# A change to a kernel

A Trainium2 kernel in raw Bass. Each change is traced through the code before it is run; then its result is given, and at the end why.

## The inputs

From the reference program:

~~~python
D_MODEL = 1024
BATCH = 1
SEQ = 512
DEPTH = 2
HEAD_DIM = 64
H_A = 8
KV_RANK = 128
H_IDX = 8
D_IDX = 64
TOPK_MAX = 256
H_B = 8
Q_BLOCK = 128
N_BUCKETS = 32
T5_MAX_DIST = 128
G_C = 8
CHUNK = 128
C_WIDTH = G_C * HEAD_DIM
G_D = 8
D_WIDTH = G_D * HEAD_DIM
CONV_W = 3
D_FF = 2816
N_EVEN = (DEPTH + 1) // 2
N_ODD = DEPTH // 2
ALPHA = (2.0 * DEPTH) ** 0.25
BETA = (8.0 * DEPTH) ** -0.25
LN_EPS = 1e-5
EVEN_WIDTHS = (H_A * HEAD_DIM, KV_RANK, H_IDX * D_IDX, D_IDX, H_IDX,
               H_B * HEAD_DIM, H_B * HEAD_DIM, H_B * HEAD_DIM, H_B)
ODD_WIDTHS = (C_WIDTH, C_WIDTH, D_WIDTH, D_WIDTH, D_WIDTH)
EVEN_PROJ = sum(EVEN_WIDTHS)
ODD_PROJ = sum(ODD_WIDTHS)
EVEN_MIX = H_A * HEAD_DIM + H_B * HEAD_DIM
ODD_MIX = C_WIDTH + D_WIDTH
DEPTH_2 = 1
CTX_LEN = 256
GRID_W = 64
ATT_HEADS = 8
ATT_KV_HEADS = 2
ATT_GROUP = ATT_HEADS // ATT_KV_HEADS
ATT_HEAD_DIM = 64
ATT_WIDTH = ATT_HEADS * ATT_HEAD_DIM
ATT_KV_WIDTH = ATT_KV_HEADS * ATT_HEAD_DIM
ROPE_THETA = 10000.0
def setup_inputs(seed=0):
    out = dict(first_inputs(seed))
    for name, value in second_inputs(seed + 1).items():
        if name != "x":
            out[name + "_2"] = value
    return out
def setup_inputs(seed=0):
    import zlib
    import numpy as np
    out = dict(_drawn_inputs(seed))
    spreads = {}
    factors = {'rel_bias': 3.224,
     'od_sgu_g': 8.0,
     'od_sgu_b': 3.558,
     'ctx_2': 6.271,
     'c_ctx_2': 2.825,
     'b_mod_2': 2.71,
     'g_norm1_2': 8.0,
     'g_q_2': 8.0,
     'g_k_2': 8.0,
     'lb_raw_2': 8.0,
     'g_hg_2': 8.0,
     'g_norm2_2': 8.0,
     'g_final_2': 2.732}
    for name, (base, spread) in spreads.items():
        noise = np.random.default_rng([zlib.crc32(name.encode()), seed]).standard_normal(out[name].shape)
        drawn = base * np.exp(spread * noise) if base else spread * noise
        out[name] = __import__('jax').numpy.asarray(drawn.astype(out[name].dtype))
    for name, factor in factors.items():
        out[name] = (out[name] * factor).astype(out[name].dtype)
    return out
~~~

## The kernel

This version passes the check below. Parts that the changes do not touch are left out, as marked.

~~~python
import math
from contextlib import ExitStack
import concourse.bass as bass
import numpy as np
from concourse import mybir
F32 = mybir.dt.float32
F32R = mybir.dt.float32r
U8 = mybir.dt.uint8
ALU = mybir.AluOpType
ACT = mybir.ActivationFunctionType
AX = mybir.AxisListType
P = 128
D = 1024
KD = D // P
T = 512
NB = T // P
LC = 256
HEADS, HD = 8, 64
D_IDX = 64
# ... lines 20 to 23 left out
ALPHA = (2.0 * 2) ** 0.25
# ... lines 25 to 39 left out
RAW, SPLIT = 4, 2
CHUNK = 11 * P
class Weights:
    def __init__(self, signals, dram, kt, before):
        self.dram, self.n, self.kt, self.cols = dram, dram.shape[0], kt, kt * P
        self.before, self.next, self.order = before, None, None
        self.loaded, self.high, self.low, self.used = signals
        self.c0 = before.c0 + before.n if before else 0
        self.l0 = [before.l0[s] + len(range(s, before.n, RAW)) if before else 0 for s in range(RAW)]
        self.freed = [before.c0 + max(range(s, before.n, SPLIT)) + 1 if before else 0 for s in range(SPLIT)]
class Steps:
    def __init__(self, sem):
        self.sem, self.n = sem, 0
# ... lines 53 to 56 left out
def build(nc, A, out):
    with ExitStack() as ctx:
        def sem(name):
            return ctx.enter_context(nc.semaphore(name))
# ... lines 61 to 77 left out
        xT = keep("xT", [P, KD, T])
# ... lines 79 to 81 left out
        mean_of = keep("mean_of", [P, P])
        cols = keep("cols", [P, A["cols"].shape[1]])
        modT = keep("modT", [P, 48, 2])
# ... lines 85 to 87 left out
        psum = ctx.enter_context(nc.psum_tensor("psum", [P, 8 * T], F32))
        bank = [psum[:, b * T:(b + 1) * T] for b in range(8)]
        signals = ([sem(f"w_loaded{s}") for s in range(RAW)], sem("w_high"), sem("w_low"), sem("w_used"))
        W, before = {}, None
# ... lines 92 to 128 left out
        def chunks(eng, n, body, first=0):
# ... lines 130 to 138 left out
        def tiles(eng, n, body, first=0):
            full = n // RAW
# ... lines 141 to 151 left out
        def products(pe, w, slot, right, acc, k0=0, first=True, last=True):
# ... lines 153 to 155 left out
        x_ready = sem("x_ready")
        X = (xH, xL)
        acc_free = [sem("acc_free0"), sem("acc_free1")]
# ... lines 159 to 163 left out
        class Stage(Part):
            def __init__(self, w, right, per=1, x_base=None, emptied_by=None):
                self.w, self.right, self.per, self.x_base = w, right, per, x_base
                self.f0 = list(freed)
                nt = w.n // per
                for b in range(2):
                    freed[b] += len(range(b, nt, 2))
# ... lines 171 to 175 left out
            def bank_of(self, j):
                return (j // self.per) % 2
            def free_at(self, i, j):
                return i * (RAW // self.per // 2) + (self.f0[self.bank_of(j)] + j // self.per // 2 + 1)
            def emptied(self, ins, j):
                ins.then_inc(acc_free[self.bank_of(j)], 1)
            def finished(self, eng, i, j):
                eng.wait_ge(self.w.used, i * RAW + (self.w.c0 + j + 1))
# ... lines 184 to 224 left out
            def high(self, act, i, j, ahead):
                if ahead:
                    split_high(act, self.w, i, j + SPLIT)
                elif self.follow:
                    split_high(act, self.follow.w, 0, i * RAW + j + SPLIT - self.w.n)
            def low(self, dve, i, j, ahead):
                if ahead:
                    split_low(dve, self.w, i, j + SPLIT)
                elif self.follow:
                    split_low(dve, self.follow.w, 0, i * RAW + j + SPLIT - self.w.n)
        class Project(Stage):
            def __init__(self, w, hT, x_base):
                super().__init__(w, X, 1, x_base)
                self.hT = hT
# ... lines 239 to 248 left out
        at = ARENA
        hT, at = sb("ev_hT", [P, EV_N, T], at=at)
        near, at = sb("near_bias", [P, HEADS, 2 * P], at=at)
        far, at = sb("far_bias", [P, HEADS], at=at)
        w_uk, at = sb("w_uk", [P, 4, P], at=at)
        w_uv, at = sb("w_uv", [P, HEADS, HD], at=at)
        c_tm, at = sb("c_tm", [P, NB, P], at=at)
        v_tm, at = sb("v_tm", [P, NB, HEADS * HD], at=at)
        wtm, at = sb("wtm", [P, NB, HEADS], at=at)
        fq8, at = sb("fq8", [P, NB, HEADS], at=at)
        cumf, at = sb("cumf", [HEADS, T], at=at)
        causal, at = sb("causal", [P, P], at=at)
        ncum8, at = sb("ncum8", [P, HEADS, T], at=at)
        top8, at = sb("top8", [P, 8], at=at)
# ... lines 263 to 266 left out
        pTa, at = sb("pTa", [P, NB, 4, P], at=at)
        pTb, at = sb("pTb", [P, 2, NB, P], at=at)
        Xa_at = at
        Xa, at = sb("addend", [P, 3, T], at=at)
# ... lines 271 to 336 left out
        with nc.Block() as block:
# ... lines 338 to 365 left out
            def _(pool):
# ... lines 367 to 377 left out
                for u, (kind, i, h) in enumerate(units):
# ... lines 379 to 381 left out
                    X = Xa[:, u % 3, :]
# ... lines 383 to 402 left out
            def _(act):
# ... lines 404 to 430 left out
                def relu(n):
# ... lines 432 to 436 left out
                    nc.scalar.activation(rbuf[:, n % 2, 0:n_w], bank[2 + n % 3][:, 0:n_w], ACT.Relu,
                                         scale=float(D_IDX) ** -0.5).then_inc(a["relu"], 1)
# ... lines 439 to 442 left out
                for c in range(GROUP_FROM):
# ... lines 444 to 452 left out
                    if c in TURN_TILES:
                        n = turn_order.index(c)
                        if n:
                            act.wait_ge(a["turned"], n + 1)
                            src = bank[7][:, :].rearrange("p (s c) -> p s c", s=NB)
                            dst = c_tm[:, :, :] if n == 1 else v_tm[:, :, (n - 2) * P:(n - 1) * P]
# ... lines 459 to 471 left out
                def prob_out(u):
                    kind, i, h = units[u]
                    if kind == "b":
                        dst = pTb[:, u % 2, 0:i + 1, :]
                        if u >= 2:
                            act.wait_ge(a["pv_b"], u - 1)
                    else:
                        g = h // 4
                        dst = pT_a[g][:, 0:i + 1, h % 4, :]
# ... lines 481 to 487 left out
                def step(s):
# ... lines 489 to 496 left out
                    if s >= 13 and (s - 13) % 8 == 0 and (s - 13) // 8 < HEADS // 2:
# ... lines 498 to 501 left out
                        dst = o_b[:, m, :] if m < 2 else xH[:, 4 + m, :]
# ... lines 503 to 532 left out
            def _(dve):
# ... lines 534 to 543 left out
                def add_score(n):
# ... lines 545 to 547 left out
                    if h == 0:
                        ins = nc.vector.tensor_scalar(S, r, wtm[:, i, 0:1], None, ALU.mult)
                    else:
                        dve.wait_ge(a["score"], n)
                        ins = nc.vector.scalar_tensor_tensor(S, r, wtm[:, i, h:h + 1], S, ALU.mult, ALU.add)
                    ins.then_inc(a["score"], 1)
                left = {i: rounds_of for i in range(1, NB)}
                def select(i, number):
                    S = scores[i][:, :]
# ... lines 557 to 600 left out
                def step(s):
# ... lines 602 to 605 left out
                    if s < len(units):
                        kind, i, h = units[s]
# ... lines 608 to 612 left out
                        nc.vector.tensor_tensor_reduce(
                            out=tl[:, s % RING, 0:n], in0=logits_bank(s)[:, 0:n], in1=Xa[:, s % 3, 0:n],
                            scale=-1.0 if kind == "a" else -float(HD) ** -0.5, scalar=3.0e38, op0=ALU.add, op1=ALU.min,
# ... lines 616 to 650 left out
            def _(pe):
# ... lines 652 to 699 left out
                def logits(u):
                    kind, i, h = units[u]
# ... lines 702 to 777 left out
                def part(c, ks):
                    b = c % 2
                    if ks[0] == 0:
                        pe.wait_ge(acc_free[b], ev.f0[b] + c // 2 + 1)
                        pe.wait_ge(w.low, w.c0 + c + 1)
# ... lines 783 to 803 left out
        hidH, at = sb("hidH", [P, NFF, T], F32R, at=HID)
        hidL, at = sb("hidL", [P, NFF, T], F32R, at=at)
        scratch = at - 9 * T * 4
        sq, at_s = sb("sq", [P, 2, T], at=scratch)
        rstd, at_s = sb("rstd", [P, T], at=at_s)
        yt, at_s = sb("y", [P, 3, T], at=at_s)
        ht, at_s = sb("h", [P, 3, T], at=at_s)
        zsum, at = sb("zsum", [P, T], at=at)
        ab, at = sb("gate_value", [P, 2, T], at=at)
        hid, at = sb("hid", [P, T], at=at)
# ... lines 814 to 816 left out
        csil, at = sb("c_silu", [P, D], at=MOD)
        cctx, at = sb("cctx_silu", [P, D], at=at)
        mod_raw, at = sb("mod_raw", [P, 2, D], at=at)
        mod_part, at = sb("mod_part", [P, RAW, 2], at=at)
# ... lines 821 to 824 left out
        class Modulation:
# ... lines 826 to 852 left out
            def row_sums(self, s, silu, column):
                return nc.vector.tensor_tensor_reduce(out=mod_product, in0=mod_raw[:, s, :], in1=silu[:, :], scale=1.0, scalar=0.0,
                                                      op0=ALU.mult, op1=ALU.add, accum_out=column)
# ... lines 856 to 876 left out
            def finish(self, dve):
                bm = A["place"]["b_mod"]
                dve.wait_ge(mod_kept, self.loops + self.both // RAW + 1)
                for v, n in enumerate((mod_n, mod_ctx)):
                    nc.vector.tensor_tensor(modT[:, 0:n, v], modT[:, 0:n, v], cols[:, bm:bm + n], ALU.add).then_inc(mod_evac, 1)
                dve.wait_ge(mod_evac, 2)
                for n, (scale, v, g) in enumerate(((8, 0, "g1"), (32, 0, "g2"), (8, 1, "g1"))):
                    g0 = A["place"][g]
                    nc.vector.scalar_tensor_tensor(gmod[:, n, :], modT[:, scale:scale + KD, v], 1.0, cols[:, g0:g0 + KD],
                                                   ALU.add, ALU.mult).then_inc(mod_evac, 1)
        s_zsum = sem("z_summed")
        s_out = sem("stored")
        nm = {n: sem("norm_" + n) for n in ("off", "sq", "zsq", "mean", "mean_sq", "var", "xc", "sum", "rstd", "y", "affine", "high")}
        count = dict.fromkeys([*nm, "zsum", "tap", "conv", "silu", "hid", "hid_hi", "hid_lo", "warm"], 0)
        ff = {n: sem("ffn_" + n) for n in ("tap", "conv", "silu", "hid", "hid_hi", "hid_lo")}
        def load_table(function):
            n, e = take("warm", 1), A["place"]["eps"]
            nc.scalar.activation(warm[:, n:n + 1], cols[:, e:e + 1], function)
        def take(name, n):
            count[name] += n
            return count[name] - n
        zsq, tile_sq = hid, ab
        class Residual(Stage):
            def __init__(self, w, right, per, gate=None, hidden=None, x_base=None, mods=None):
# ... lines 901 to 908 stand in the diff
            def written(self, eng, t):
                i, r = t
# ... lines 911 to 918 stand in the diff
                chunks(eng, self.w.n, body, RAW)
            def gpsimd(self, pool):
                if self.mods:
                    self.mods.load_both(pool)
            def after_chunk(self, pe, j):
                if j == 2 and self.gate is None:
                    pe.wait_ge(acc_free[0], self.f0[0] + 2)
                    nc.tensor.matmul(bank[6][:, :], mean_of[:, :], xT[:, 0, :], start=True, stop=True).then_inc(nm["mean"], 1)
            def tensor(self, pe):
                if self.x_base is not None:
                    self.first_chunks(pe)
                else:
                    for j in range(RAW):
                        self.chunk(pe, 0, j)
                        self.after_chunk(pe, j)
                tiles(pe, self.w.n, lambda i, j: self.chunk(pe, i, j), RAW)
            def square(self, act, i, r):
                nt = RAW // self.per
                self.written(act, (i, r))
                if not (isinstance(i, int) and i * nt + r < 2):
                    act.wait_ge(nm["zsq"], i * nt + (self.c["zsq"] + r))
# ... lines 940 to 954 stand in the diff
                    dve.wait_ge(ff["hid_lo"], self.hidden)
                if self.gate is None:
# ... lines 957 to 1047 stand in the diff
                e, r = A["place"]["eps"] + self.eps, rstd[:, 0:self.n]
# ... lines 1049 to 1057 stand in the diff
                act.wait_ge(nm["rstd"], self.at("rstd", 0))
                nc.scalar.activation(r, r, ACT.Exp, scale=-0.5).then_inc(nm["rstd"], 1)
# ... lines 1060 to 1083 stand in the diff
                            y = self.x[:, t, :]
                            nc.vector.scalar_tensor_tensor(y, y, self.gain(t), rstd[:, :], ALU.mult, ALU.mult).then_inc(nm["y"], 1)
                            continue
                        if self.kind == "ln":
# ... lines 1088 to 1110 stand in the diff
                super().__init__(w, X, 1, x_base)
                self.taps, self.mods = taps, mods
                conv = taps is not None
                self.c = {n: take(n, m) for n, m in (("tap", 2 * NFF * conv), ("conv", 2 * NFF * conv), ("silu", NFF * conv),
                                                     ("hid", NFF * conv), ("hid_hi", NFF), ("hid_lo", NFF))}
                self.done = self.c["hid_lo"] + NFF
# ... lines 1117 to 1120 left out
            def scalar(self, act):
                load_table(ACT.Silu)
                self.first_high(act)
                def tile(i, j, ahead):
                    gate, value = ab[:, 0, :], ab[:, 1, :]
                    if self.taps is None:
                        if j % 2 == 0:
                            self.finished(act, i, j)
                            self.emptied(nc.scalar.activation(gate, bank[0][:, :], ACT.Silu), j)
                    else:
                        if j % 2:
                            act.wait_ge(acc_free[0], self.free_at(i, j - 1) + 1)
                            nc.scalar.activation(gate, gate, ACT.Silu).then_inc(ff["silu"], 1)
                        self.finished(act, i, j)
                        nc.scalar.activation(value if j % 2 else gate, bank[j % 2][:, :], ACT.Copy,
                                             scale=self.tap(i, j, 2)).then_inc(ff["tap"], 1)
                    self.high(act, i, j, ahead)
                    if j % 2:
                        if self.taps is None:
                            act.wait_ge(acc_free[1], self.free_at(i, j) + 1)
# ... lines 1141 to 1151 left out
            def vector(self, dve):
                self.first_low(dve)
                def tile(i, j, ahead):
                    b = j % 2
                    if self.taps is not None:
                        acc, y = bank[b], ab[:, b, :]
                        dve.wait_ge(ff["tap"], i * RAW + (self.c["tap"] + j + 1))
                        nc.vector.scalar_tensor_tensor(y[:, 1:T], acc[:, 0:T - 1], self.tap(i, j, 1), y[:, 1:T],
                                                       ALU.mult, ALU.add).then_inc(ff["conv"], 1)
# ... lines 1161 to 1163 left out
                    if b:
                        if self.taps is None:
                            dve.wait_ge(acc_free[0], self.free_at(i, j - 1) + 1)
# ... lines 1167 to 1169 left out
                        else:
                            dve.wait_ge(ff["silu"], self.pair("silu", i, j))
                            dve.wait_ge(acc_free[1], self.free_at(i, j) + 1)
# ... lines 1173 to 1191 left out
        class Store(Part):
            def __init__(self, norm):
                self.norm = norm
# ... lines 1195 to 1200 left out
        def param(name, n=1):
            return lambda t: col[:, A["place"][name] + t, :]
# ... lines 1203 to 1232 left out
        csq, at = sb("ctx_square", [P, 2, LC], at=place_c)
        czsq, at = sb("ctx_square_sum", [P, LC], at=at)
        crstd, at = sb("ctx_rstd", [P, LC], at=at)
        cy, at = sb("ctx_y", [P, 2, LC], at=at)
        cfull, at = sb("ctx_full", [P, 2, LC], at=at)
        assert at <= MOD
        cx = {n: sem("ctx_" + n) for n in ("sq", "zsq", "mean", "rstd", "y", "high", "full")}
        class Context:
# ... lines 1241 to 1243 left out
            def square(self, act, t):
                act.wait_ge(s_ctx, 16)
                if t >= 2:
                    act.wait_ge(cx["zsq"], t - 1)
                nc.scalar.activation(csq[:, t % 2, :], cT[:, t, :], ACT.Square).then_inc(cx["sq"], 1)
            def add_square(self, dve, t):
                dve.wait_ge(cx["sq"], t + 1)
                if t == 0:
                    nc.vector.tensor_copy(czsq[:, :], csq[:, 0, :]).then_inc(cx["zsq"], 1)
                else:
                    dve.wait_ge(cx["zsq"], t)
                    nc.vector.tensor_tensor(czsq[:, :], czsq[:, :], csq[:, t % 2, :], ALU.add).then_inc(cx["zsq"], 1)
            def mean(self, pe):
                pe.wait_ge(cx["zsq"], KD)
                nc.tensor.matmul(bank[7][:, 0:LC], mean_of[:, :], czsq[:, :], start=True, stop=True).then_inc(cx["mean"], 1)
# ... lines 1259 to 1272 left out
            def high(self, act, t):
                if t == 0:
                    act.wait_ge(mod_evac, 5)
                act.wait_ge(cx["y"], t + 1)
                nc.scalar.activation(cH[:, t, :], cy[:, t % 2, :], ACT.Identity, bias=modT[:, t, 1:2], scale=gmod[:, 2, t:t + 1])\
                    .then_inc(cx["high"], 1)
            def full(self, pool, t):
                if t == 0:
                    pool.wait_ge(mod_evac, 5)
                pool.wait_ge(cx["y"], t + 1)
                if t >= 2:
                    pool.wait_ge(c_ready, t - 1)
                nc.gpsimd.tensor_scalar(cfull[:, t % 2, :], cy[:, t % 2, :], gmod[:, 2, t:t + 1], modT[:, t, 1:2], ALU.mult, ALU.add)\
                    .then_inc(cx["full"], 1)
            def low(self, dve, t):
                dve.wait_ge(cx["high"], t + 1)
                dve.wait_ge(cx["full"], t + 1)
                nc.vector.tensor_tensor(cL[:, t, :], cfull[:, t % 2, :], cH[:, t, :].bitcast(F32), ALU.subtract).then_inc(c_ready, 1)
        mods, ctx_norm = Modulation(), Context()
        od_hT, at = sb("od_hT", [P, OD_N, T], at=ARENA)
        sgu_w, at = sb("sgu_w", [P, HEADS, P], at=at)
        sgu_b, at = sb("sgu_b", [P, 4, P], at=at)
        sgu_g, at = sb("sgu_g", [P, HEADS * HD], at=at)
        vtm, at = sb("v_gated", [P, NB, HEADS * HD], at=at)
        mixb, _ = sb("mixed", [P, 4, T], at=at)
        vsq, at = sb("v_square", [P, NB, HEADS * HD], at=at)
        vst, at = sb("v_stat", [P, 3, NB * HEADS], at=at)
# ... lines 1300 to 1305 left out
        class OddMixer(Project):
            def __init__(self, w, x_base):
                super().__init__(w, od_hT, x_base)
                self.x0 = take("x_ready", KD)
                self.normed, self.last_conv = 10, 18
# ... lines 1311 to 1356 left out
            def scalar(self, act):
                self.first_high(act)
                k, e = A["place"]["od_conv"], A["place"]["eps"]
                def tap(m):
                    act.wait_ge(o["gz"], m + 1)
                    nc.scalar.activation(od_hT[:, OD_GC + m, :], od_hT[:, OD_Z + m, :], ACT.Copy,
                                         scale=col[:, k + 3 * m + 2, :]).then_inc(o["tap"], 1)
# ... lines 1364 to 1366 left out
                def high(t):
                    act.wait_ge(o["full"], 5 + t if t < 4 else t - 3)
                    nc.scalar.activation(xH[:, t, :], od_hT[:, self.result_tile(t), :], ACT.Copy).then_inc(o["high"], 1)
                for c in range(OD_N - 1):
# ... lines 1371 to 1373 left out
                    if c == 7:
                        act.wait_ge(o["own"], 7)
                        nc.scalar.activation(vsq[:, :, :], vtm[:, :, :], ACT.Square).then_inc(o["square"], 1)
# ... lines 1377 to 1381 left out
                    if c == 9:
                        act.wait_ge(o["own"], 8)
                        nc.scalar.activation(vst[:, 2, :], vst[:, 1, :], ACT.Ln, bias=cols[:, e:e + 1], scale=1.0 / HD)\
                            .then_inc(o["rstd"], 1)
                        ctx_norm.rstd_log(act)
                        act.wait_ge(o["rstd"], 1)
                        nc.scalar.activation(vst[:, 2, :], vst[:, 2, :], ACT.Exp, scale=-0.5).then_inc(o["rstd"], 1)
# ... lines 1389 to 1402 left out
            def vector(self, dve):
# ... lines 1404 to 1410 left out
                def values_in():
# ... lines 1412 to 1416 left out
                    wait(step(nc.vector.tensor_reduce(vst[:, 0, :], groups(vtm), AX.X, ALU.add)))
                def centre():
                    wait(step(nc.vector.tensor_scalar(vst[:, 0, :], vst[:, 0, :], 1.0 / HD, None, ALU.mult)))
                    assert step(nc.vector.tensor_tensor(groups(vtm), groups(vtm), per_group(0), ALU.subtract)) == 7
                def square_sums():
                    dve.wait_ge(o["square"], 1)
                    assert step(nc.vector.tensor_reduce(vst[:, 1, :], groups(vsq), AX.X, ALU.add)) == 8
                def normalise():
                    dve.wait_ge(o["rstd"], 2)
# ... lines 1426 to 1432 left out
                def conv(m):
# ... lines 1434 to 1437 left out
                    step(nc.vector.scalar_tensor_tensor(y[:, 2:T], x[:, 0:T - 2], col[:, k + 3 * m, :], y[:, 2:T],
                                                        ALU.mult, ALU.add))
                def gated(m):
# ... lines 1441 to 1443 left out
                    nc.vector.tensor_tensor(y, y, od_hT[:, OD_GC + m, :], ALU.mult).then_inc(o["full"], 1)
                def mixed(m):
                    dve.wait_ge(o["mix"], m + 1)
                    step(nc.vector.tensor_tensor(mixb[:, m, :].rearrange("p (c t) -> p c t", c=NB),
                                                 bank[2 + m][:, :].rearrange("p (c t) -> p c t", c=NB),
                                                 sgu_b[:, m, :].unsqueeze(1).to_broadcast([P, NB, P]), ALU.add))
                def units(m):
# ... lines 1451 to 1453 left out
                    nc.vector.tensor_tensor(y, y, mixb[:, m, :], ALU.mult).then_inc(o["full"], 1)
                then = {5: [values_in], 6: [centre], 8: [square_sums], 10: [normalise],
# ... lines 1456 to 1459 left out
                def low(t):
                    dve.wait_ge(o["high"], t + 1)
                    nc.vector.tensor_tensor(xL[:, t, :], od_hT[:, self.result_tile(t), :], xH[:, t, :].bitcast(F32), ALU.subtract)\
                        .then_inc(x_ready, 1)
                for c in range(OD_N):
                    if c < OD_N - 1:
                        self.low(dve, 0, c, c + SPLIT < OD_N)
# ... lines 1467 to 1470 left out
                    if 2 <= c < 6:
                        ctx_norm.add_square(dve, 2 * c - 4)
                        ctx_norm.add_square(dve, 2 * c - 3)
                    if 10 <= c < 10 + KD:
                        ctx_norm.normed(dve, c - 10)
                    if 12 <= c < 12 + KD:
                        ctx_norm.low(dve, c - 12)
                low(0)
                low(1)
                units(3)
                low(2)
                low(3)
                self.low(dve, 0, OD_N - 1, False)
                for t in range(4, KD):
# ... lines 1485 to 1504 stand in the diff
        SB_LIST = [("hq", 0), ("hq", 1), ("ff", 0), ("fb", 0), ("i", 0), ("ff", 1), ("fb", 1), ("i", 1),
                   ("hq", 2), ("ff", 2), ("fb", 2), ("i", 2), ("hq", 3), ("ff", 3), ("fb", 3), ("i", 3),
                   ("k", 0), ("v", 0), *(("q", m) for m in range(4)), *(("hg", m) for m in range(HG))]
        PLACE = {"hq": SB_HQ, "ff": SB_FF, "fb": SB_FB, "i": SB_I, "k": SB_K, "v": SB_V, "q": SB_Q, "hg": SB_HG}
        W["sb_in"].order = tuple(PLACE[name] + m for name, m in SB_LIST)
# ... lines 1510 to 1534 left out
        sb_hT, at = sb("sb_hT", [P, SB_TILES, T], at=ARENA)
        sb_hc, at = sb("sb_hc", [P, CTX_TILES, LC], at=at)
        REGION = at
        kx, at = sb("gla_k", [P, 4, T], at=at)
        mixed, at = sb("gla_mixed", [P, 3, T], at=at)
        ksum, at = sb("gla_key_sum", [P, T], at=at)
        kds, at = sb("gla_keys_decayed", [P, 5 * P], at=at)
        kd_tm, at = sb("gla_kd_tm", [P, 5, P], at=at)
        inside, at = sb("gla_inside", [P, T], at=at)
        LATE = at
        eb, at = sb("gla_since", [P, 3, T], at=at)
        state, at = sb("gla_state", [P, 2, NB, P], at=at)
        aT, at = sb("gla_weights", [P, 2, NB, P], at=at)
        v_tm7, at = sb("gla_v_tm", [P, 2, NB + 2, P], at=at)
        turn64, at = sb("rope_turn", [P, P], at=at)
        mean64, at = sb("mean_of_head", [P, P], at=at)
# ... lines 1551 to 1557 left out
        lbs, at = sb("gla_lb", [P, 6, U7], at=split_at + 3 * CHUNK * 4 + SLACK)
        gain_hg, at = sb("gla_gain", [P, 1], at=at)
        assert at <= split_end
        rope, at = sb("rope", [P, 4, T], at=CTX_AT)
        nrot, at = sb("head_rot", [P, 2, T], at=at)
        nsin, at = sb("head_sin", [P, 2, T], at=at)
        qst, at = [], CTX_AT
# ... lines 1565 to 1569 left out
        kall, at = sb("keys", [P, NK], at=REGION + 2 * T * 4)
        kst, at = sb("keys_split", [P, 2, 2, NK], F32R, at=at)
        vall, at = sb("values", [P, KT, P], at=at)
        st2, at = sb("stat2", [P, 3, 32], at=at)
        assert at <= LATE
        pT2, at = sb("probs_t", [P, KT, 4, P], at=LATE)
        pr2, at = sb("probs2", [P, 4, NK], at=ARENA + 8 * T * 4)
# ... lines 1577 to 1581 left out
        b = {n: sem("sec_" + n) for n in ("scaled", "sq", "mean", "rstd", "gain", "rot", "cos", "sin", "roped", "k_hi", "k_lo", "q_hi",
# ... lines 1583 to 1616 left out
        def halves(ap, u, n):
            h = P >> (n + 1)
            v = ap.rearrange("p (b t) -> p b t", t=2 * h)
            low, high = v[:, :, 0:h], v[:, :, h:2 * h]
# ... lines 1621 to 1655 left out
        class SecondMixer(Stage):
# ... lines 1657 to 1719 left out
                    nc.gpsimd.tensor_tensor(mk, halves(kx[:, u % 4, :], u, l)[1], ek, ALU.mult).then_inc(g["mult"], 1)
# ... lines 1721 to 1730 left out
            def scalar(self, act):
# ... lines 1732 to 1772 left out
                def kd_out(u, half):
# ... lines 1774 to 1776 left out
                    dst = kd_tm[:, 0:3, :] if half == 0 else kd_tm[:, 3:5, :]
                    src = bank[5][:, 0:(3 - half) * P].rearrange("t (c k) -> t c k", c=3 - half)
                    nc.scalar.activation(dst, src, ACT.Copy).then_inc(g["turned_out"], 1)
                def v_out(hd, half):
# ... lines 1781 to 1783 left out
                    dst = v_tm7[:, hd % 2, 0:NB, :] if half == 0 else v_tm7[:, hd % 2, NB:NB + 2, :]
# ... lines 1785 to 1831 left out
                    nc.scalar.activation(nrs[n], head_tile(n), ACT.Square).then_inc(b["sq"], 1)
# ... lines 1833 to 1974 left out
                    nc.vector.tensor_scalar(head_tile(n), head_tile(n), gain_of(n), None, ALU.mult).then_inc(b["gain"], 1)
# ... lines 1976 to 2057 left out
            def tensor(self, pe):
                w = self.w
                self.first_pair(pe)
                def part(c, ctx, k0):
# ... lines 2062 to 2066 left out
                    right = (cH, cL) if ctx else self.right
# ... lines 2068 to 2127 left out
                def mean(hd):
                    pe.wait_ge(g["sq"], hd + 1)
                    nc.tensor.matmul(bank[7][:, :], mean_of[:, :], osq, start=True, stop=True).then_inc(g["mean"], 1)
# ... lines 2131 to 2149 left out
                def head_mean(n):
                    pe.wait_ge(b["sq"], n + 1)
# ... lines 2152 to 2154 left out
                    elif n == 1:
                        pe.wait_ge(b["rstd"], 1)
                    else:
                        pe.wait_ge(b["sin"], n - 1)
                    nc.tensor.matmul(bank[2][:, 0:width(n)], mean64[:, :], nrs[n], start=True, stop=True).then_inc(b["mean"], 1)
                def head_turn(v):
                    pe.wait_ge(b["gain"], v + 1)
                    pe.wait_ge(b["rstd"], v + 2)
# ... lines 2163 to 2215 left out
                def values(n):
                    kv, half = (n // 2) % 2, n % 2
                    if n == 0:
                        pe.wait_ge(g["rstd"], 2 * HG - 1)
# ... lines 2220 to 2231 left out
                    if TURN <= u < U2 + TURN:
                        turn(u - TURN)
                    if u >= PV and (u - PV) % 2:
                        values((u - PV) // 2)
        stages.append(SecondMixer(W["sb_in"], X, 1, stages[-1].ready[1]))
        run(stages)
# ... lines 2238 to 2247 stand in the diff
    half = N_BUCKETS // 2
    n = np.maximum(dist, 0)
    nf = np.maximum(n, 1).astype(np.float32)
    large = half + (np.log(nf / np.float32(half)) / np.float32(math.log(T5_MAX / half)) * np.float32(N_BUCKETS - half)).astype(np.int32)
    return np.where(n < half, n, np.minimum(large, N_BUCKETS - 1))
def rope_constants():
# ... lines 2254 to 2266 left out
    scale = np.float32(HD ** -0.5)
    return np.kron(np.eye(2), turn).T, np.stack([c * scale, s * scale, c, s], axis=1)
def level_masks():
    t = np.arange(P)
    m = []
    for l in range(P.bit_length() - 1):
        h = P >> (l + 1)
        same, upper = t[:, None] // (2 * h) == t[None, :] // (2 * h), t // h % 2 == 1
        m.append(same & ~upper[:, None] & upper[None, :])
# ... lines 2276 to 2338 left out
    column("eps", np.tile(np.array([[LN_EPS, RMS_EPS]], np.float32), (P, 1)))
# ... lines 2340 to 2371 left out
~~~

## The check

Each version is built for the chip and then run in the instruction-level simulator with its race detector on. The run must end, and the outputs must be finite and agree with the reference within bounds. A version can fail by a data race, a semaphore race, a deadlock, NaN or inf, wrong values, a read of memory that it has not written, or a refusal by the build. The simulator fills memory that was never written with NaN and refuses most reads of bytes that still belong to an earlier tile.

## Change 1, to the kernel above

~~~diff
--- before.py
+++ after.py
@@ -901,8 +901,8 @@
                 super().__init__(w, right, per, x_base)
                 self.gate, self.hidden, self.mods = gate, hidden, mods
                 ln = gate is None
-                self.c = {n: take(n, m) for n, m in (("zsum", (KD + 1) * ln), ("mean", 1 * ln), ("off", KD * ln), ("sq", KD),
-                                                     ("zsq", KD + 1))}
+                self.c = {n: take(n, m) for n, m in (("zsum", KD * ln), ("mean", 1 * ln), ("off", KD * ln), ("sq", KD),
+                                                     ("zsq", KD))}
             def right_ready(self, pe, j):
                 if self.hidden is not None:
                     pe.wait_ge(ff["hid_lo"], self.hidden - (self.per - 1 - j) * self.w.kt)
@@ -911,8 +911,9 @@
                 nt = RAW // self.per
                 if self.gate is None:
                     eng.wait_ge(nm["off"], i * nt + (self.c["off"] + r + 1))
-                else:
-                    eng.wait_ge(acc_free[r % 2], i * (nt // 2) + (self.f0[r % 2] + r // 2 + 2))
+                eng.wait_ge(acc_free[r % 2], i * (nt // 2) + (self.f0[r % 2] + r // 2 + 2))
+            def last_written(self, eng):
+                self.written(eng, (self.w.n // RAW, -1))
             def after_tiles(self, eng, body):
                 for j in range(RAW):
                     body(0, j, RAW > j and j + SPLIT < self.w.n)
@@ -940,15 +941,20 @@
                 nc.scalar.activation(tile_sq[:, r % 2, :], xT[:, i * nt + r, :], ACT.Square).then_inc(nm["sq"], 1)
             def scalar(self, act):
                 self.first_high(act)
-                nt = RAW // self.per
                 def chunk(i, j, ahead):
+                    t = j // self.per
+                    if isinstance(i, int) and i * RAW + j == self.w.n - 1:
+                        load_table(ACT.Ln)
+                        self.square(act, i, t)
+                        return
                     self.high(act, i, j, ahead)
                     if j % self.per == self.per - 1:
-                        t = j // self.per
-                        if not (isinstance(i, int) and i * nt + t == 0):
-                            self.square(act, i, t - 1)
+                        if not isinstance(i, int) or i:
+                            self.square(act, i, t)
+                        elif t:
+                            for n in range(0 if t == 1 else t, t + 1):
+                                self.square(act, 0, n)
                 self.after_tiles(act, chunk)
-                self.square(act, self.w.n // RAW, -1)
             def vector(self, dve):
                 self.first_low(dve)
                 if self.hidden is not None:
@@ -957,91 +963,113 @@
                     nc.vector.memset(zsum[:, :], 0.0).then_inc(s_zsum, 1)
                 nc.vector.memset(zsq[:, :], 0.0).then_inc(nm["zsq"], 1)
                 nt = RAW // self.per
-                def take_off(i, r):
-                    t = i * nt + r
-                    x, b = xT[:, t, :], r % 2
+                def take_off(i, r, scale):
                     dve.wait_ge(nm["mean"], self.c["mean"] + 1)
-                    dve.wait_ge(acc_free[b], i * (nt // 2) + (self.f0[b] + r // 2 + 2))
-                    nc.vector.scalar_tensor_tensor(x, bank[6][:, :], -float(KD), x, ALU.mult, ALU.add).then_inc(nm["off"], 1)
-                    dve.wait_ge(nm["off"], i * nt + (self.c["off"] + r + 1))
+                    x = xT[:, i * nt + r, :]
+                    nc.vector.scalar_tensor_tensor(x, bank[6][:, :], scale, x, ALU.mult, ALU.add).then_inc(nm["off"], 1)
+                def add_tile(i, r):
+                    self.written(dve, (i, r))
                     dve.wait_ge(s_zsum, i * nt + (self.c["zsum"] + r + 1))
-                    nc.vector.tensor_tensor(zsum[:, :], zsum[:, :], x, ALU.add).then_inc(s_zsum, 1)
+                    nc.vector.tensor_tensor(zsum[:, :], zsum[:, :], xT[:, i * nt + r, :], ALU.add).then_inc(s_zsum, 1)
                 def add_square(i, r):
                     dve.wait_ge(nm["sq"], i * nt + (self.c["sq"] + r + 1))
                     dve.wait_ge(nm["zsq"], i * nt + (self.c["zsq"] + r + 1))
                     nc.vector.tensor_tensor(zsq[:, :], zsq[:, :], tile_sq[:, r % 2, :], ALU.add).then_inc(nm["zsq"], 1)
                 def chunk(i, j, ahead):
-                    b = self.bank_of(j)
+                    b, r = self.bank_of(j), j // self.per
+                    begun = isinstance(i, int) and i * nt + r < 2
                     if self.mods:
                         self.mods.sum_both(dve, i, j)
-                    if j % self.per == self.per - 1:
-                        t0 = j // self.per
-                        x = xT[:, i * nt + t0, :]
-                        self.finished(dve, i, j)
+                    if j % self.per < self.per - 1:
+                        self.low(dve, i, j, ahead)
+                        return
+                    x = xT[:, i * nt + r, :]
+                    if not begun:
+                        add_square(i, r - 1)
                         if self.gate is None:
-                            ins = nc.vector.scalar_tensor_tensor(x, x, ALPHA, bank[b][:, :], ALU.mult, ALU.add)
-                        else:
-                            ins = nc.vector.scalar_tensor_tensor(x, bank[b][:, :], modT[:, i * nt + (self.gate + t0), 0:1], x,
-                                                                 ALU.mult, ALU.add)
-                        self.emptied(ins, j)
-                        if isinstance(i, int) and i * RAW + j == self.w.n - 1:
-                            return
-                        self.low(dve, i, j, ahead)
-                        if self.gate is None and not (isinstance(i, int) and i * nt + t0 < 1):
-                            take_off(i, t0 - 1)
-                        if not (isinstance(i, int) and i * nt + t0 < 2):
-                            add_square(i, t0 - 2)
+                            take_off(i, r, -KD / ALPHA)
+                            dve.wait_ge(nm["off"], i * nt + (self.c["off"] + r + 1))
+                    self.finished(dve, i, j)
+                    if self.gate is None:
+                        ins = nc.vector.scalar_tensor_tensor(x, x, ALPHA, bank[b][:, :], ALU.mult, ALU.add)
                     else:
-                        self.low(dve, i, j, ahead)
+                        ins = nc.vector.scalar_tensor_tensor(x, bank[b][:, :], modT[:, i * nt + (self.gate + r), 0:1], x,
+                                                             ALU.mult, ALU.add)
+                    self.emptied(ins, j)
+                    if isinstance(i, int) and i * RAW + j == self.w.n - 1:
+                        return
+                    self.low(dve, i, j, ahead)
+                    if begun and r:
+                        if self.gate is None:
+                            for n in range(2):
+                                dve.wait_ge(acc_free[n], self.f0[n] + 2)
+                                take_off(0, n, -float(KD))
+                            add_tile(0, 0)
+                            add_tile(0, 1)
+                        add_square(0, 0)
+                    elif not begun and self.gate is None:
+                        add_tile(i, r)
                 self.after_tiles(dve, chunk)
-                i = self.w.n // RAW
-                if self.gate is None:
-                    take_off(i, -2)
-                    take_off(i, -1)
-                for r in (-3, -2, -1):
-                    add_square(i, r)
+            def last_high(self, act):
+                self.high(act, 0, self.w.n - 1, False)
+            def last_low(self, dve):
                 self.low(dve, 0, self.w.n - 1, False)
         def keep_clock(pe, number):
             for _ in range(number):
                 nc.tensor.matmul(bank[5][:, 0:P], mean_of[:, :], ident[:, :], start=True, stop=True)
         class Norm(Part):
-            def __init__(self, kind, x, gain, shift, eps, right=None, ready=None, n=T, source=None):
+            def __init__(self, kind, x, gain, shift, eps, right=None, ready=None, n=T, source=None, before=None):
                 self.kind, self.x, self.gain, self.shift, self.eps, self.n = kind, x, gain, shift, eps, n
-                self.right, self.source = right, source
+                self.right, self.source, self.before = right, source, before
                 ln = kind == "ln"
                 self.c = {m: take(m, k) for m, k in (
-                    ("mean", ln), ("mean_sq", ln), ("var", ln), ("xc", KD * ln), ("rstd", 2), ("high", KD if right else 0),
-                    ("sq", KD if source else 0), ("sum", KD if source else 1), ("y", KD), ("affine", KD * (kind != "final")))}
+                    ("mean", ln), ("mean_sq", ln), ("var", ln), ("xc", KD * ln), ("rstd", 2),
+                    ("high", KD if right else KD // 2 * ln), ("sq", KD if source else 0), ("sum", KD if source else 1),
+                    ("y", KD), ("affine", KD // 2 * (kind != "final")))}
                 self.zsum, self.zsq = count["zsum"], count["zsq"]
                 self.ready = ready
             def at(self, name, t):
                 return self.c[name] + t + 1
             def summed(self):
                 return self.at("sum", KD - 1 if self.source else 0)
+            def full_there(self, eng, t):
+                if t % 2 == 0:
+                    eng.wait_ge(nm["affine"], self.at("affine", t // 2))
+                else:
+                    eng.wait_ge(nm["high"], self.at("high", t if self.right else t // 2))
+            def full_of(self, t):
+                return self.x[:, t, :] if self.kind == "ln" else ht[:, t % 3, 0:self.n]
             def tensor(self, pe):
-                if self.kind == "ln":
-                    keep_clock(pe, 14)
-                    pe.wait_ge(s_zsum, self.zsum)
-                    nc.tensor.matmul(bank[6][:, :], mean_of[:, :], zsum[:, :], start=True, stop=True).then_inc(nm["mean"], 1)
                 if self.c["rstd"]:
                     pe.wait_ge(nm["rstd"], self.c["rstd"])
+                if self.kind == "ln":
+                    pe.wait_ge(s_zsum, self.zsum)
+                    pe.wait_ge(nm["off"], self.before.c["off"] + KD)
+                    nc.tensor.matmul(bank[6][:, :], mean_of[:, :], zsum[:, :], start=True, stop=False)
+                    self.before.last_written(pe)
+                    nc.tensor.matmul(bank[6][:, :], mean_of[:, :], self.x[:, KD - 1, :], start=False, stop=True).then_inc(nm["mean"], 1)
                 if self.c["var"] and not self.source:
                     pe.wait_ge(nm["var"], self.c["var"])
                 if not self.source:
                     pe.wait_ge(nm["zsq"], self.zsq)
-                    nc.tensor.matmul(bank[7][:, :], mean_of[:, :], zsq[:, :], start=True, stop=True).then_inc(nm["sum"], 1)
+                    nc.tensor.matmul(bank[7][:, :], mean_of[:, :], zsq[:, :], start=True, stop=False)
+                    pe.wait_ge(nm["sq"], self.before.c["sq"] + KD)
+                    nc.tensor.matmul(bank[7][:, :], mean_of[:, :], tile_sq[:, (KD - 1) % 2, :], start=False, stop=True)\
+                        .then_inc(nm["sum"], 1)
                     if self.right:
-                        keep_clock(pe, 20)
+                        keep_clock(pe, 16)
                     return
                 for t in range(KD):
                     pe.wait_ge(nm["sq"], self.at("sq", t))
                     nc.tensor.matmul(bank[7][:, 0:self.n], mean_of[:, :], sq[:, t % 2, 0:self.n],
                                      start=t == 0, stop=t == KD - 1).then_inc(nm["sum"], 1)
             def scalar(self, act):
-                load_table(ACT.Ln)
                 if self.source:
+                    load_table(ACT.Ln)
                     for t in range(KD):
-                        act.wait_ge(*self.source(t))
+                        if t % 2:
+                            self.source.full(act, t)
+                        self.source.full_there(act, t)
                         if t >= 2:
                             act.wait_ge(nm["sum"], self.at("sum", t - 2))
                         nc.scalar.activation(sq[:, t % 2, 0:self.n], self.x[:, t, :], ACT.Square).then_inc(nm["sq"], 1)
@@ -1049,9 +1077,12 @@
                 if self.kind == "ln":
                     act.wait_ge(nm["mean"], self.at("mean", 0))
                     nc.scalar.activation(r, bank[6][:, :], ACT.Square).then_inc(nm["mean_sq"], 1)
+                    self.before.last_high(act)
                     act.wait_ge(nm["var"], self.at("var", 0))
                     var = r
                 else:
+                    if self.before:
+                        self.before.last_high(act)
                     act.wait_ge(nm["sum"], self.summed())
                     var = bank[7][:, 0:self.n]
                 nc.scalar.activation(r, var, ACT.Ln, bias=cols[:, e:e + 1]).then_inc(nm["rstd"], 1)
@@ -1060,24 +1091,35 @@
                 if self.right:
                     for t in range(KD):
                         act.wait_ge(nm["y"], self.at("y", t))
+                        if t % 2:
+                            self.full(act, t)
                         nc.scalar.activation(self.right[0][:, t, :], yt[:, t % 3, 0:self.n], ACT.Identity, bias=self.shift(t),
                                              scale=self.gain(t)).then_inc(nm["high"], 1)
+            def full(self, act, t):
+                act.wait_ge(nm["y"], self.at("y", t))
+                if self.kind == "rms" and t >= 3:
+                    act.wait_ge(self.ready[0], self.ready[1] + t - 2)
+                ins = nc.scalar.activation(self.full_of(t), yt[:, t % 3, 0:self.n], ACT.Identity, bias=self.shift(t), scale=self.gain(t))
+                if not self.right:
+                    ins.then_inc(nm["high"], 1)
             def centre(self, dve, t):
                 if self.kind == "ln" and t < KD:
                     nc.vector.tensor_tensor(self.x[:, t, :], self.x[:, t, :], bank[6][:, :], ALU.subtract).then_inc(nm["xc"], 1)
             def vector(self, dve):
-                early = 5
                 if self.kind == "ln":
                     dve.wait_ge(nm["mean_sq"], self.at("mean_sq", 0))
+                    self.centre(dve, 0)
                     dve.wait_ge(nm["sum"], self.summed())
                     nc.vector.tensor_tensor(rstd[:, :], bank[7][:, :], rstd[:, :], ALU.subtract).then_inc(nm["var"], 1)
-                    for t in range(early):
-                        self.centre(dve, t)
+                if self.before:
+                    self.before.last_low(dve)
+                for t in range(1, 4):
+                    self.centre(dve, t)
                 dve.wait_ge(nm["rstd"], self.at("rstd", 1))
                 for t in range(KD + 1):
                     if t < KD:
                         if t >= 3 and self.kind != "final":
-                            dve.wait_ge(nm["affine"], self.at("affine", t - 3))
+                            self.full_there(dve, t - 3)
                             if self.right:
                                 dve.wait_ge(nm["high"], self.at("high", t - 3))
                         if self.kind == "final":
@@ -1088,23 +1130,22 @@
                             dve.wait_ge(nm["xc"], self.at("xc", t))
                         nc.vector.tensor_tensor(yt[:, t % 3, 0:self.n], self.x[:, t, :], rstd[:, 0:self.n], ALU.mult)\
                             .then_inc(nm["y"], 1)
-                        self.centre(dve, t + early)
                     if t and self.right:
                         v = t - 1
-                        dve.wait_ge(nm["affine"], self.at("affine", v))
+                        self.full_there(dve, v)
                         dve.wait_ge(nm["high"], self.at("high", v))
-                        full = self.x[:, v, :] if self.kind == "ln" else ht[:, v % 3, 0:self.n]
-                        nc.vector.tensor_tensor(self.right[1][:, v, :], full, self.right[0][:, v, :].bitcast(F32),
+                        nc.vector.tensor_tensor(self.right[1][:, v, :], self.full_of(v), self.right[0][:, v, :].bitcast(F32),
                                                 ALU.subtract).then_inc(self.ready[0], 1)
+                    if t >= 2:
+                        self.centre(dve, t + 2)
             def gpsimd(self, pool):
                 if self.kind == "final":
                     return
-                for t in range(KD):
+                for t in range(0, KD, 2):
                     pool.wait_ge(nm["y"], self.at("y", t))
-                    dst = self.x[:, t, :] if self.kind == "ln" else ht[:, t % 3, 0:self.n]
                     if self.kind == "rms" and t >= 3:
                         pool.wait_ge(self.ready[0], self.ready[1] + t - 2)
-                    nc.gpsimd.tensor_scalar(dst, yt[:, t % 3, 0:self.n], self.gain(t), self.shift(t), ALU.mult, ALU.add)\
+                    nc.gpsimd.tensor_scalar(self.full_of(t), yt[:, t % 3, 0:self.n], self.gain(t), self.shift(t), ALU.mult, ALU.add)\
                         .then_inc(nm["affine"], 1)
         class Up(Stage):
             def __init__(self, w, x_base, taps=None, mods=None):
@@ -1485,20 +1526,19 @@
                     low(t)
         def layer(l, out_name, x_base=None, mods=None):
             n = [Residual(W[out_name], X, 1, x_base=x_base)]
-            n.append(Norm("ln", xT, param(f"ln_g{l}0"), param(f"ln_b{l}0"), 0, X, (x_ready, take("x_ready", KD))))
+            n.append(Norm("ln", xT, param(f"ln_g{l}0"), param(f"ln_b{l}0"), 0, X, (x_ready, take("x_ready", KD)), before=n[0]))
             n.append(Up(W[f"up{l}"], n[1].ready[1], A["place"][f"conv{l}"], mods))
             n.append(Residual(W[f"down{l}"], (hidH, hidL), 2, hidden=n[2].done, mods=mods))
             return n
         count["x_ready"] = KD
         stages = layer(0, "ev_out", mods=mods)
         stages[0].primed = True
-        stages.append(Norm("ln", xT, param("ln_g01"), param("ln_b01"), 0, X, (x_ready, take("x_ready", KD))))
+        stages.append(Norm("ln", xT, param("ln_g01"), param("ln_b01"), 0, X, (x_ready, take("x_ready", KD)), before=stages[-1]))
         stages.append(OddMixer(W["od_in"], stages[-1].ready[1]))
         stages += layer(1, "od_out", x_base=stages[-1].x0)
-        stages.append(Norm("ln", xT, param("ln_g11"), param("ln_b11"), 0))
-        x_there = stages[-1]
+        stages.append(Norm("ln", xT, param("ln_g11"), param("ln_b11"), 0, before=stages[-1]))
         stages.append(Norm("rms", xT, lambda t: gmod[:, 0, t:t + 1], lambda t: modT[:, t, 0:1], 1, X,
-                           (x_ready, take("x_ready", KD)), source=lambda t: (nm["affine"], x_there.at("affine", t))))
+                           (x_ready, take("x_ready", KD)), source=stages[-1]))
         U7 = 2 * HG
         LEVELS = P.bit_length() - 1
         JOBS = U7 * LEVELS
@@ -2238,10 +2278,10 @@
         stages = [Residual(W["sb_out"], X, 1, gate=16)]
         stages[0].primed = True
         stages.append(Norm("rms", xT, lambda t: gmod[:, 1, t:t + 1], lambda t: modT[:, 24 + t, 0:1], 1, X,
-                           (x_ready, take("x_ready", KD))))
+                           (x_ready, take("x_ready", KD)), before=stages[-1]))
         stages.append(Up(W["up2"], stages[-1].ready[1]))
         stages.append(Residual(W["down2"], (hidH, hidL), 2, gate=40, hidden=stages[-1].done))
-        stages.append(Norm("final", xT, param("gf"), None, 1))
+        stages.append(Norm("final", xT, param("gf"), None, 1, before=stages[-1]))
         stages.append(Store(stages[-1]))
         run(stages)
 def t5_bucket(dist):
~~~

### Trace

1. Hunks in order.
- `Residual.__init__`: "zsum" and "zsq" reserve KD = 8 counts instead of 9.
- `written` now always waits on `acc_free`, besides "off" for LN. `last_written` is new.
- ACT `scalar`: squares tile t in its own chunk (tile 0 in tile 1's), loads the Ln table at the last chunk, and skips that chunk's `high`.
- DVE `vector`: subtracts the shift before the write for t >= 2 (scale `-KD / ALPHA`), and adds only tiles 0..6 to `zsum`/`zsq`. `last_high`/`last_low` are new.
- `Norm`: bank 6 and bank 7 each take two matmuls, `centre` is spread differently, and odd affine tiles move from Pool to ACT (`full`). Counts of "high" and "affine" change.
- Constructors pass `before=` and `source=stages[-1]`.

2. Counts of `s_zsum`. The memset gives 1. `add_tile(0, 0)` and `add_tile(0, 1)` run at tile 1, then tiles 2..6 one each, and the last chunk returns first. That makes 1 + 7 = 8 = KD. Before adding tile t the wait is c + t + 1, which is the memset plus t adds. `self.zsum = count["zsum"]` in the Norm is therefore c + 8, and it is met.

3. Counts of "zsq". The memset, `add_square(0, 0)` at tile 1, and `add_square(i, r - 1)` at tiles 2..7 cover tiles 0..6, again 8. At r = 0 in trip i the call is `add_square(i, -1)`: the wait is `i * nt + c`, the count for tile i*nt - 1, and the slot is -1 % 2 = 1, right because nt is 4 or 2.

4. Can ACT overwrite a `tile_sq` slot too early? `square` of tile t waits for zsq >= c + t, which is the memset plus adds 0..t-2. Slot t % 2 was last used by t - 2. Tile 7 waits for c + 7, so tile 5 has been added and slot 1 is free. PE then reads `tile_sq[:, (KD - 1) % 2, :]`, slot 1, after sq >= c + 8.

5. Is the algebra right? For t >= 2, x becomes x - (8/ALPHA)·m, and then ALPHA·x + acc = ALPHA·x0 + acc - 8m. Tiles 0 and 1 subtract 8m after the write. Every tile has the same shift, as before. Bank 6 then receives the sum of seven tiles plus tile 7 through `mean_of`; bank 7 likewise for squares. Both use start=True, stop=False and then start=False, stop=True, with no other `start` in that bank between, so the PSUM page's rule about the first matmul of a group holds.

6. Does `last_written` name tile 7? For per = 1, n = 8: i = 2, nt = 4, r = -1, giving off c + 8 and `acc_free[1]` at 2*2 + f0 + (-1) + 2 = f0 + 5. Tile 7 is the fourth in bank 1: f0 + 3 + 2 = f0 + 5. For per = 2, n = 16: 4*1 + f0 + 1, the same. Correct.

7. Is bank 6 overwritten under a reader? The eighth `take_off` happens before tile 7's write, and PE waits `self.before.c["off"] + KD` before the first matmul. All eight DVE reads have finished. In `after_chunk` the earlier matmul reads `xT[:, 0, :]`, and `take_off` waits for "mean" before altering it.

8. Does the pipeline at tile 1 deadlock? DVE at j = 1 (per = 1) issues `self.low` for chunk 3 before `take_off`. PE's chunk 2 needs only the split done at chunk 0 and tile 0's bank. PE then waits `acc_free[0]` f0 + 2, which is tile 0's write, and raises "mean". ACT at j = 1 issues `high`, then squares 0 and 1 after their "off". DVE's `add_square(0, 0)` follows the take-offs. For per = 2 the same happens at j = 3, again after PE's chunk 2. `first_chunks` is left out; the previous code already waited for "mean" in chunk 1, so the demand is not earlier there.

9. A middle trip, tile 5: DVE waits for sq of tile 4. ACT got there after `high` for two chunks ahead and needs only tile 4's write, which precedes on DVE. No cycle appears.

10. Last chunk: ACT skips `high` and DVE skips `low`. They are restored by `last_high`/`last_low` with i = 0, j = n - 1, hence index n - 1 + 2 - n = 1 of the follower. Each Residual is followed by a Norm given `before=`; six of each. `load_table` runs six times plus once for the source norm: 7 as before, so `warm` columns do not grow. ACT's `last_high` lies before its wait on "var"; DVE produces "var" before `last_low`, so neither blocks the other.

11. `centre`: tile 0 early, 1..3 next, then 4..7 at t = 2..5, each before its "xc" wait (tile 4 at t = 4). Tile 0 was squared before zsq; tile 7's readers are covered by "mean" and "sum". In `centre`, DVE reads bank 6 only after ACT's `mean_sq`, when PE has left bank 6.

12. Odd tiles. `full` with `right` carries no increment; DVE reads its result after "high" of the same tile, attached to the next ACT instruction. Is that completion enough? The Trainium skill's page on PSUM describes ScalarE's queue as strict FIFO and engine-attached updates as firing on completion. The later `activation` goes through the same engine, so its increment follows the earlier write. The two instructions read the same `yt` slot and write different buffers, so no same-engine read-after-write exists. This is the least directly signalled access.

13. Slots of `yt` and `ht`. DVE rewrites `yt[t % 3]` after `full_there(t - 3)` and "high" t - 3. For rms, `ht[1]` goes ACT (t = 1) then Pool (t = 4), which waits ready + 2: low 1 finished. ACT at t = 3 waits ready + 1, low 0. Affine is 4 counts, waits t // 2. Both closed.

14. Source norm. Its `scalar` ends after rstd; `full` for odd t is called from the rms `scalar`, incrementing "high" (4 reserved, `t // 2`). DVE of the source at t = 4 waits high 1; ACT reaches it needing y 1 and affine 0, both earlier. ACT at t >= 2 needs sum t - 2 from PE, which needs only sq. Tiles 5..7 of `yt` are consumed before rms rstd, hence before rewriting. `stages[-1]` at that point is the g11 norm, and its kind is "ln", so `ready` None is never indexed.

15. `yt` and `rstd` overlie the end of `hidL`. The first write, ACT's Square into `rstd`, follows "mean", which now follows tile 7's write and so all PE reads of `hidL`. Operands of `full` match the existing Identity `activation`; Pool touches SBUF only.

16. No count, order or value was found wrong. The riskiest new access is DVE's read of an ACT-written odd tile without its own increment, closed by `self.at("high", t if self.right else t // 2)` and ACT's FIFO. The remaining doubt is how the race detector treats that, and the unseen `first_chunks`. The version is expected to pass.

Verdict before the run: it passes the check (chance of passing: 85 in 100).

### Result

The version passed the check.

## Why change 1 passed

A near version failed with a data race:

~~~text
PsumBankConflict: PSUM bank conflict (core 0): Activation READ(psum) and the earlier DVE READ(psum) both use PSUM bank 6, partitions 0-31, and nothing orders them: the earlier instruction is DVE instruction #467 and engine Activation is only synchronized with DVE instructions through #465.
Prior Instruction I-5723 : DVE TensorTensor out=[dt.float32@xT_52_set+512:[[4096, 128], [1, 512]]] in=[dt.float32@xT_52_set+512:[[4096, 128], [1, 512]], dt.float32@psum_set+3072:[[4096, 128], [1, 512]]] op=AluOpType.subtract  update:S[norm_xc]++1
[cut]
~~~

From that version to this one:

~~~diff
--- before.py
+++ after.py
@@ -923,5 +923,5 @@
                     self.mods.load_both(pool)
             def after_chunk(self, pe, j):
-                if j == self.per and self.gate is None:
+                if j == 2 and self.gate is None:
                     pe.wait_ge(acc_free[0], self.f0[0] + 2)
                     nc.tensor.matmul(bank[6][:, :], mean_of[:, :], xT[:, 0, :], start=True, stop=True).then_inc(nm["mean"], 1)
@@ -947,5 +947,4 @@
                         load_table(ACT.Ln)
                         self.square(act, i, t)
-                        self.high(act, i, j, ahead)
                         return
                     self.high(act, i, j, ahead)
@@ -1012,4 +1011,6 @@
                         add_tile(i, r)
                 self.after_tiles(dve, chunk)
+            def last_high(self, act):
+                self.high(act, 0, self.w.n - 1, False)
             def last_low(self, dve):
                 self.low(dve, 0, self.w.n - 1, False)
@@ -1077,7 +1078,10 @@
                     act.wait_ge(nm["mean"], self.at("mean", 0))
                     nc.scalar.activation(r, bank[6][:, :], ACT.Square).then_inc(nm["mean_sq"], 1)
+                    self.before.last_high(act)
                     act.wait_ge(nm["var"], self.at("var", 0))
                     var = r
                 else:
+                    if self.before:
+                        self.before.last_high(act)
                     act.wait_ge(nm["sum"], self.summed())
                     var = bank[7][:, 0:self.n]
@@ -1104,13 +1108,11 @@
             def vector(self, dve):
                 if self.kind == "ln":
-                    dve.wait_ge(nm["mean"], self.at("mean", 0))
+                    dve.wait_ge(nm["mean_sq"], self.at("mean_sq", 0))
                     self.centre(dve, 0)
-                    self.centre(dve, 1)
-                    dve.wait_ge(nm["mean_sq"], self.at("mean_sq", 0))
                     dve.wait_ge(nm["sum"], self.summed())
                     nc.vector.tensor_tensor(rstd[:, :], bank[7][:, :], rstd[:, :], ALU.subtract).then_inc(nm["var"], 1)
                 if self.before:
                     self.before.last_low(dve)
-                for t in range(2, 4):
+                for t in range(1, 4):
                     self.centre(dve, t)
                 dve.wait_ge(nm["rstd"], self.at("rstd", 1))
~~~

The easiest break was PSUM bank 6. ACT reads it with `nc.scalar.activation(r, bank[6][:, :], ACT.Square)` and DVE reads it in every `centre`. Two reads of one bank by two engines already conflict: the message says so, and the Trainium skill's PSUM page counts reads against reads as a collision.

This version keeps them apart with `dve.wait_ge(nm["mean_sq"], self.at("mean_sq", 0))` placed ahead of `self.centre(dve, 0)`, so the Square has completed before DVE's first centring.

The near version waited only for "mean" there, ran `centre` 0 and 1, and waited for "mean_sq" afterwards. ACT's Square also starts on "mean", so nothing ordered the two. The message fits: the DVE subtract reads psum+3072, which is 6 × 512, bank 6; it writes `xT`+512, tile 1, and updates `norm_xc`, so it is `self.centre(dve, 1)`. The cut message does not print the ACT instruction; it is likely the Square.

The new sums also hold. Seven tiles go through `zsum` and `zsq`, and the eighth enters by a second matmul with `start=False` after `last_written` or the last "sq" count.

On a chip. No chip run of this version is shown, and a pass in the simulator leaves that open.

The trace in hindsight. The forecast was right. Step 11 decided it: "DVE reads bank 6 only after ACT's `mean_sq`", the very order that the near version lacked, though step 16 ranked another access as riskiest.

Step 15 is false in scope: "The first write, ACT's Square into `rstd`" holds only for LN. After `down2` comes the "final" norm, whose first write is the Ln into `rstd`; it waits for "sum", which follows the eighth "sq" and thus tile 7's write.

Two uses of "only" are too strong, without harm. In step 9, `square` of tile 4 also waits for "off" of that tile and for "zsq" through tile 2's add, but DVE issues both before tile 4's write. In step 14, PE also waits once for the earlier "rstd" counts, which ACT raises before its squares.

The seven calls of step 10 are those with `ACT.Ln`; `Up` also calls `load_table(ACT.Silu)`, which the change leaves alone, so the total still does not grow.

The other counts recount correctly: 8 for `zsum` and `zsq`, and f0 + 5.

The pass settles for the checker both doubts of step 16: the odd-tile read behind the next ACT increment, and `first_chunks`. Step 8 rested partly on that left-out code.

To carry over. When a change moves reads of a PSUM bank earlier on one engine, check that their wait covers every other engine's access to that bank, reads included, unless that access is itself ordered after them; a shared wait on the producing matmul does not order two readers.
